# A change to a kernel

A Trainium2 kernel in raw Bass. Each change is traced through the code before it is run; then its result is given, and at the end why.

## The inputs

From the reference program:

~~~python
D_MODEL = 1024
BATCH = 1
SEQ = 512
DEPTH = 2
DEC_BATCH = 8
DEC_SEQ = 8
PAST_LEN = 1024
PAGE_SIZE = 128
N_A_LAYERS = DEPTH // 2
N_B_LAYERS = DEPTH - N_A_LAYERS
D_RNN = D_MODEL
N_LRU_BLOCKS = 8
LRU_BLOCK = D_RNN // N_LRU_BLOCKS
CONV_WIDTH = 4
LRU_C = 8.0
N_HEADS = 8
HEAD_DIM = D_MODEL // (2 * N_HEADS)
V_DIM = 2 * HEAD_DIM
D_FF = 2816
ROPE_THETA = 10000.0
Q_BLOCK = 128
NORM_EPS = 1e-6
N_ADA = 9
kernel_name = "yoco_hawk_diff_attn_macaron_adaln"
~~~

The reference program's inputs, by name, type and shape:

~~~text
x_prompt: float32 [1, 512, 1024]
x_sample: float32 [8, 8, 1024]
c_prompt: float32 [1, 1024]
c_sample: float32 [8, 1024]
state_conv: float32 [1, 8, 3, 1024]
state_h: float32 [1, 8, 1024]
cache_k: float32 [80, 128, 8, 2, 64]
cache_v: float32 [80, 128, 8, 128]
page_table: int32 [8, 8]
ada_w: float32 [2, 1024, 9216]
ada_b: float32 [2, 9216]
norm_g: float32 [2, 3, 1024]
ffn_w_gu: float32 [2, 2, 1024, 5632]
ffn_w_d: float32 [2, 2, 2816, 1024]
a_w_in: float32 [1, 1024, 2048]
a_conv_w: float32 [1, 4, 1024]
a_conv_b: float32 [1, 1024]
a_w_rg: float32 [1, 8, 128, 128]
a_b_rg: float32 [1, 1024]
a_w_ig: float32 [1, 8, 128, 128]
a_b_ig: float32 [1, 1024]
a_lambda: float32 [1, 1024]
a_w_out: float32 [1, 1024, 1024]
kv_ada_w: float32 [1024, 2048]
kv_ada_b: float32 [2048]
kv_norm_g: float32 [1024]
w_kv: float32 [1024, 2048]
b_w_q: float32 [1, 1024, 1024]
b_lambda: float32 [1, 4, 64]
b_subln_g: float32 [1, 128]
b_w_o: float32 [1, 1024, 1024]
final_g: float32 [1024]
~~~

## The kernel

This version passes the check below. Parts that the changes do not touch are left out, as marked.

~~~python
from contextlib import ExitStack
import math
import numpy as np
import concourse.bass as bass
from concourse import mybir
F32 = mybir.dt.float32
F32R = mybir.dt.float32r
I32 = mybir.dt.int32
ALU = mybir.AluOpType
ACT = mybir.ActivationFunctionType
AXX = mybir.AxisListType.X
P = 128
D_MODEL = 1024
SEQ = 512
# ... lines 15 to 18 left out
N_HEADS = 8
HEAD_DIM = 64
# ... lines 21 to 30 left out
T = SEQ + S_TOK
TH = T // 2
PB = SEQ - TH
# ... lines 34 to 82 left out
CREDITS = {"k_out0": 16, "k_out1": 16, "v_out0": 16, "v_out1": 16, "w_done": 2, "w_lo": 2, "s0_free": 2,
           "s1_free": 2,
           "res_tmp": 1, "h_lo": 2,
           "rg_conv": NCV, "rg_scan": 2 * NSC, "rg_gate": NGA, "gates_done": 2, "rope_done": 2, "v_turned": 1,
           "v_ready": 2, "p_ready": 1, "att_ready": 2, "tp_done": 1, "attT_ready": 1, "pv_done": 8, "o_evac": 1,
           "nmx_ready": 1, "kg_done": 2, "ss_full": 1, "sp_ready": 1, "c_ready": 1, "at_done": 1,
           "at_ready": 1, "pvs_done": 1, "os_picked": 1, "os_evac": 1}
def trunk(nc, consts, xT, page_table, ada_w, w_gu, w_d4, w_d6, w_in, w_gate, w_out, w_kv, w_q, w_o, k_cache, v_cache,
# ... lines 91 to 104 left out
    def ffn(layer, which):
# ... lines 106 to 110 left out
        for c, tiles in enumerate(CHUNKS):
# ... lines 112 to 116 left out
            down(src=src, k=tiles, sums=(c == len(CHUNKS) - 1), gate=(tile0 + 8 * chunk0 + 16, 0.5) if c == 0 else None,
                 last=(layer == 1 and which == 1 and c == 3), narrow=True, then_fast=(c < 3), turn_b=(c == 0))
# ... lines 119 to 154 left out
    with ExitStack() as ctx:
# ... lines 156 to 238 left out
        R = region
# ... lines 240 to 251 left out
        oT, ks, vs = R["oT"], R["ks"], R["vs"]
        kh, vh = [R["kh0"], R["kh1"]], [R["vh0"], R["vh1"]]
        q_swapped, q_a, q_b = R["q_swapped"], R["q_a"], R["q_b"]
# ... lines 255 to 260 left out
        ps = ctx.enter_context(nc.psum_tensor("ps", [P, 8, 512], F32))
# ... lines 262 to 292 left out
        def c(name, a=0, b=None):
            at, n = CONST[name]
            return cst[:, at + a:at + (n if b is None else b)]
# ... lines 296 to 301 left out
        sems = {}
# ... lines 303 to 333 left out
        def _(sp):
# ... lines 335 to 341 left out
            def ada_loads(g, half):
# ... lines 343 to 358 left out
                if ADA_ORDER[n][0] in FIRSTS:
                    first = ADA_ORDER[n][0]
                    before = next(s for s in plan if s["kind"] == "norm" and s["u"] == first)
                    if first not in LATE_FIRST and first != 96:
                        sp.wait_ge(sems["w_done"], before["u"] - 4 + CREDITS["w_done"])
# ... lines 364 to 389 left out
            def v_load(b, p):
                page = page_of(b, p, v_cache)
                if b and not (b == 1 and p >= 4):
                    sp.wait_ge(sems["v_used"], N_PAGES * (b - 1) + p + 1)
                to = (vr if b else first_vr)[p]
                sp.dma_start(to[:, :], v_cache[bass.ds(page, 1)].rearrange("o p n -> p (o n)"))\
                    .then_inc(sems[f"v_full{p}"], 16)
            def head_load(h):
# ... lines 398 to 400 left out
                sp.dma_start(kh[j][:, :], kT_out[h, :, 0:SEQ]).then_inc(sems[f"kh_full{j}"], 16)
                sp.dma_start(vh[j][:, :, :], v_prompt[h]).then_inc(sems[f"vh_full{j}"], 16)
            for s in plan:
                u0 = s["u"]
                if s["units"]:
                    for i in range(s.get("loaded", 0) // 2, s["units"] // 2):
                        for j in range(2):
                            unit_load(s["src"], s["row"] + 2 * i + j, u0 + 2 * i + j, j)
                            if s["kind"] == "q" and (i, j) == (1, 0):
                                sp.wait_ge(sems["pt_in"], 16)
                                sp.wait_ge(sems["ada_done"], N_MOD_TILES // 8 - 1)
                                sp.wait_ge(sems["w_done"], u0 + CREDITS["w_done"])
# ... lines 413 to 417 left out
                                sp.dma_start(ks[:, :, :], kT_out[:, :, SEQ:T].rearrange("h p s -> p h s"))\
                                    .then_inc(sems["s_small"], 16)
                                sp.dma_start(vs[:, :, :], v_sample.rearrange("h s e -> s h e"))\
                                    .then_inc(sems["s_small"], 16)
                            if s["kind"] == "rglru":
                                sp.wait_ge(sems["gates_done"], 2 * i + j - 1 + CREDITS["gates_done"])
                                sp.dma_start(gw[j], w_gate[2 * i + j]).then_inc(sems[f"gw_full{j}"], 16)
                if s["kind"] == "q":
# ... lines 426 to 437 stand in the diff
                        v_load(1, p)
                    for g in range(2):
                        k_load(1, g)
                    for n in range(DEC_BATCH):
# ... lines 442 to 447 left out
                        if n + 1 < DEC_BATCH:
                            for p in range(N_PAGES if n else 4):
                                v_load(n + 1, p)
# ... lines 451 to 461 left out
        def _(pe):
            credit(pe, "os_picked", "w_done", "gates_done", "v_turned", "tp_done", "pv_done", "kg_done",
# ... lines 464 to 513 left out
            def first_unit(u, j, norm, sums):
                pe.wait_ge(sems["w_lo"], splits(u) + 1 + CREDITS["w_lo"])
                pe.wait_ge(sems["s0_free"], u + CREDITS["s0_free"])
                pe.wait_ge(sems["s1_free"], u + CREDITS["s1_free"])
                ada_burst(FIRSTS[u])
                last_sums(sums, 1)
                for n in range(2):
                    if n == 1:
                        pe.wait_ge(sems["norm_s"], norm + 1)
                    for k in range(KT):
                        pe.wait_ge(sems["norm_lo"], 16 * norm + 8 * n + k + 1)
                        end = n == 1 and k == KT - 1
                        for t in range(2):
                            mm = part(j, t, n, k, plain_at, KT)
                            if end:
                                mm.then_inc(sems["w_done" if t else "out0_full"], 1)
                ada_turn(FIRSTS[u])
            def first_pair(u, norm, sums, between=None):
# ... lines 532 to 536 left out
                pe.wait_ge(sems["s1_free"], u + CREDITS["s1_free"])
                if sums:
                    last_sums(sums, 1)
                for n in range(2):
                    for m in range(2):
# ... lines 542 to 552 left out
                        for k in range(KT):
                            if m == 0:
                                pe.wait_ge(sems["norm_lo"], 16 * norm + 8 * n + k + 1)
                            for t in range(2):
                                mm = part(m, t, n, k, rhs, KT, bank=m)
                                if k == KT - 1 and n == 1:
                                    mm.then_inc(sems["w_done" if t else "out0_full"], 1)
# ... lines 560 to 567 left out
            def fast_unit(u, f, first):
                def product(i, fresh=False):
                    out = ps[:, (2 if u % 2 else 0) if PRODUCT_BANK[i] is None else PRODUCT_BANK[i], 0:TH]
                    whi, wlo = operand(w_hi, i, u), operand(w_lo, i, u)
                    for k in range(4):
                        high, low = bx[:, PRODUCT_B[i] + k, 0:TH], bx[:, PRODUCT_B[i] + k, TH:T]
                        cols = slice(P * k, P * k + P)
# ... lines 575 to 586 left out
                else:
                    pe.wait_ge(sems["s1_free"], u - 1 + CREDITS["s1_free"])
# ... lines 589 to 591 left out
                    pe.wait_ge(sems["s1_free"], u + CREDITS["s1_free"])
# ... lines 593 to 611 left out
                product(6).then_inc(sems["w_done"], 1)
# ... lines 613 to 617 left out
                pe.wait_ge(sems["s1_free"], u + CREDITS["s1_free"])
# ... lines 619 to 623 left out
                    mm.then_inc(sems["w_done" if n else "half_full"], 1)
# ... lines 625 to 628 left out
                pe.wait_ge(sems["s1_free"], u + CREDITS["s1_free"])
# ... lines 630 to 635 left out
                            mm.then_inc(sems["w_done" if t else "out0_full"], 1)
# ... lines 637 to 666 left out
                pe.wait_ge(sems["s1_free"], u + CREDITS["s1_free"])
                tile_products(j, 1, rhs, 1, k_tiles, None, 0, "w_done", freed)
# ... lines 669 to 679 left out
                pe.wait_ge(sems["s1_free"], u + 1 + CREDITS["s1_free"])
# ... lines 681 to 693 left out
            for s in plan:
# ... lines 695 to 715 left out
                if s["kind"] in ("up", "kv", "q"):
                    after_kv = s["kind"] == "up" and s["rope"] == N_HEADS and s["row"] == 0
                    for m in range(s["units"]):
# ... lines 719 to 724 left out
                        elif s["kind"] == "kv" and m == KT - 1:
                            pe.wait_ge(sems["w_lo"], splits(u) + 1 + CREDITS["w_lo"])
                            pe.wait_ge(sems["s0_free"], u + CREDITS["s0_free"])
                            pe.wait_ge(sems["s1_free"], u + CREDITS["s1_free"])
                            for k in range(KT):
# ... lines 730 to 734 left out
                                mm.then_inc(sems["w_done" if k == KT - 1 else "hh_free"], 1)
# ... lines 736 to 757 left out
                if s["kind"] == "attention":
# ... lines 759 to 836 left out
                    def scores_ahead(t):
                        n, i = t // 4, t % 4
                        if i == 0:
                            pe.wait_ge(sems[f"kh_full{n % 2}"], 16 * (n // 2) + 16)
                        scores(i, n % 2, t)
# ... lines 842 to 846 left out
                    def round_(n, j, more):
                        for i in range(4):
                            t = 4 * n + i
                            if t + 1 < 4 * N_HEADS:
                                scores_ahead(t + 1)
# ... lines 852 to 861 left out
                                sample_turn(n)
                                if more:
                                    page_scores(n + 1, 1)
                            if i >= 2:
                                page_outputs(n, i - 2)
# ... lines 867 to 878 stand in the diff
                    head_sums(N_HEADS - 1)
                    pe.wait_ge(sems["ss_sq"], 1)
                    pe.matmul(ps[:, 4, :], ones, sq_s.rearrange("p h s -> p (h s)"), start=True, stop=True)\
                        .then_inc(sems["ss_sum"], 1)
        @block.scalar
        def _(act):
            credit(act, "rg_gate", "p_ready", "attT_ready", "sp_ready", "at_ready")
            def split_unit(u, j):
                act.wait_ge(sems[f"raw_full{j}"], 16 * (u[0] + 1))
                act.wait_ge(sems["w_done"], u[1] - 1 + CREDITS["w_done"])
                n = width[u[1]]
                act.activation(w_hi[j][:, :, :].rearrange("p k n -> p (k n)")[:, 0:n], raw[j][:, 0:n], ACT.Copy)\
# ... lines 891 to 893 left out
            def high_a11(u, f, first):
                act.wait_ge(sems[f"raw_full{u % 2}"], 16 * (u // 2 + 1))
                if first:
                    act.wait_ge(sems["w_done"], u - 1 + CREDITS["w_done"])
                else:
                    used(f - 1, 1)
                act.activation(operand(w_hi, 0).rearrange("p (k c) -> p k c", c=P), quarter(u % 2, 0, 0), ACT.Copy)\
                   .then_inc(sems["fh_a11"], 1)
            def high_s12(u, f, first):
# ... lines 903 to 905 left out
                act.activation(operands(w_hi, 1), s12, ACT.Copy).then_inc(sems["fh_s12"], 1)
            def high_a12(u, f, first):
                if not first:
                    used(f - 1, 4)
                act.activation(operand(w_hi, 3).rearrange("p (k c) -> p k c", c=P), quarter(u % 2, 0, 1), ACT.Copy)\
                   .then_inc(sems["fh_a12"], 1)
            def high_s34(u, f, first):
                act.wait_ge(sems["f_sum"], 4 * f + 4)
                if first:
                    act.wait_ge(sems["w_done"], u + CREDITS["w_done"])
                else:
                    act.wait_ge(sems["out0_full"], u)
                high = act.activation(operands(w_hi, 4).rearrange("p (a k c) -> p a k c", a=2, c=P), s34_of(u % 2),
                                      ACT.Copy)
                high.then_inc(sems["fh_s34"], 1)
            def high_a22(u, f, first):
                act.wait_ge(sems["w_done"], u - (0 if first else 1) + CREDITS["w_done"])
                act.activation(operand(w_hi, 6, u).rearrange("p (k c) -> p k c", c=P), quarter(u % 2, 1, 1), ACT.Copy)\
                   .then_inc(sems["fh_a22"], 1)
            def turned_hi(n, name):
                act.wait_ge(sems["t_sum"], n)
                row = TURNED[name]
                act.activation(four(bx, row, False), four(bxf, row, True), ACT.Copy).then_inc(sems["t_hi"], 1)
            def split_half(u, j, half):
                if half == 0:
                    act.wait_ge(sems[f"raw_full{j}"], 16 * (u // 2 + 1))
                    act.wait_ge(sems["w_done"], u - 1 + CREDITS["w_done"])
                part = slice(4 * half, 4 * half + 4)
                cols = slice(4 * 256 * half, 4 * 256 * half + 4 * 256)
# ... lines 935 to 947 left out
            def ada_rows(g):
                act.wait_ge(sems["ada_done"], g + 1)
                act.activation(ada_row[g % 2], ps[:, 4 + g % 2, 0:256], ACT.Copy).then_inc(sems["ada_rows"], 1)
# ... lines 951 to 953 left out
            def square_half(st, n):
                act.wait_ge(sems["sq_sum"], 8 * st + KT - 1)
                cols = slice(TH * n, TH * n + TH)
                act.activation(sg[1][:, cols], x[:, KT - 1, cols], ACT.Square).then_inc(sems["sq_last"], 1)
            def statistics(st, n):
                act.wait_ge(sems["sums_full"], 2 * st + n + 1)
                cols = rstd[:, TH * n:TH * n + TH]
# ... lines 961 to 963 left out
                act.activation(cols, cols, ACT.Exp, scale=-0.5).then_inc(sems["rstd_ready"], 1)
            def norm_hi(s, n, k):
                i = 8 * n + k
                wide = PB if n else TH
# ... lines 968 to 971 left out
            def norm_whole(s, n, k):
                i = 8 * n + k
                wide = PB if n else TH
                act.activation(bxf[:, (20 if n else 8) + k, TH:TH + wide], ring[i % 4][:, 0:wide], ACT.Identity,
                               bias=mods[:, s["sh"] + k, 0:1]).then_inc(sems["norm_bf"], 1)
            def norm_first(s, sums, freed):
                act.wait_ge(sems["ada_evac"], s["sh"] // 8 + 1)
                for k in range(KT):
                    if freed and k < KT - 1:
                        act.wait_ge(sems["hh_free"], k + 1)
                    elif freed:
                        act.wait_ge(sems["w_done"], s["u"] + CREDITS["w_done"])
# ... lines 984 to 999 left out
            def pair_hi(u, m, n):
                if n == 0:
                    act.wait_ge(sems["pair_prod"], 2 * ups[u] + m + 1)
                else:
                    act.wait_ge(sems["s1_free"], u + m + 1 + CREDITS["s1_free"])
                act.activation(hn_hi[:, m, TH * n:TH * n + TH], sg[1 - n][:, TH * m:TH * m + TH], ACT.Copy)\
                   .then_inc(sems["h_hi" if n else "pair_hi"], 1)
            def pair_rope(u, m, n):
                kv = u == u_kv
                for t in range(1 if kv else 2):
# ... lines 1010 to 1012 left out
                    else:
                        act.wait_ge(sems["w_done" if t else "out0_full"], count("w_done" if t else "out0_full", u + m + 1))
                        act.wait_ge(sems["pair_rope"], (m if kv else 2 + 2 * m + t) + 1)
                    to, part = (swapped, m) if kv else ((q_swapped, q_a)[m], t)
                    for q in range(4):
                        cp = act.activation(to[32 * q:32 * q + 32, TH * part:TH * part + TH],
                                            ps[32 * (q ^ 1):32 * (q ^ 1) + 32, 2 * t + m, 0:TH], ACT.Copy)
                    cp.then_inc(sems["rope_swap" if n else "pair_swap"], 1)
                if kv:
                    if n == 1:
                        act.wait_ge(sems["w_done"], u + m + 1 + CREDITS["w_done"])
                    act.activation(vraw[m][:, TH * n:TH * n + TH], ps[:, 2 + m, 0:TH], ACT.Copy)\
                       .then_inc(sems["s1_free" if n else "pair_v"], 1)
# ... lines 1026 to 1057 left out
            for at, s in enumerate(plan):
# ... lines 1059 to 1097 left out
                            act.wait_ge(sems["s1_free"], u - 1 + CREDITS["s1_free"])
# ... lines 1099 to 1101 left out
                            act.wait_ge(sems["s1_free"], u + 1 + CREDITS["s1_free"])
                            act.activation(hn_hi[:, 2 * i + j, :], hf[j][:, :], ACT.Copy).then_inc(sems["h_hi"], 1)
                if s["kind"] == "fast":
                    def fast_high(m):
                        act.wait_ge(sems["s1_free"], u0 + m + 1 + CREDITS["s1_free"])
# ... lines 1107 to 1109 left out
                    for m in range(s["units"]):
                        u, f, more = u0 + m, s["fast"] + m, m + 1 < s["units"]
                        bank = 2 if u % 2 else 0
# ... lines 1113 to 1117 left out
                        act.activation(ps[:, 1, 0:TH], ps[:, bank, 0:TH], ACT.Copy).then_inc(sems["f_seed"], 1)
# ... lines 1119 to 1123 left out
                        act.wait_ge(sems["s1_free"], u + CREDITS["s1_free"])
                        act.activation(p5, ps[:, 3, 0:TH], ACT.Copy).then_inc(sems["f_p5"], 1)
# ... lines 1126 to 1139 left out
                if s["kind"] == "down":
                    if "loaded" in s:
                        act.wait_ge(sems["v_used"], N_PAGES * DEC_BATCH)
                    def squares(u, k):
                        act.wait_ge(sems["s0_free"], u + 1 + CREDITS["s0_free"])
                        square(s["stat"], k)
                        if k < KT - 2:
                            act.wait_ge(sems["s1_free"], u + 1 + CREDITS["s1_free"])
                            square(s["stat"], k + 1)
                    for m in range(s["units"]):
# ... lines 1150 to 1156 left out
                        if s.get("turn_b") and m < 2:
                            if m == 0:
                                act.wait_ge(sems["w_done"], u0 + CREDITS["w_done"])
# ... lines 1160 to 1166 left out
                    if s["sums"]:
# ... lines 1168 to 1170 left out
                        act.wait_ge(sems["s1_free"], u0 + s["units"] + CREDITS["s1_free"])
# ... lines 1172 to 1174 left out
                if s["kind"] == "rglru":
# ... lines 1176 to 1183 left out
                    def square_y(n):
                        u = u0 + n
                        act.wait_ge(sems["w_done"], u + 1 + CREDITS["w_done"])
                        act.wait_ge(sems["s1_free"], u + CREDITS["s1_free"])
# ... lines 1188 to 1211 left out
                    def product_hi(n, j):
                        act.wait_ge(sems["rg_scan"], NSC * n + SC["z_sample"] + CREDITS["rg_scan"])
                        act.activation(h_hi[:, n, :], hf[j][:, :], ACT.Copy).then_inc(sems["h_hi"], 1)
# ... lines 1215 to 1239 left out
                if s["kind"] in ("kv", "q"):
# ... lines 1241 to 1248 left out
                    if kv:
                        for j in range(2):
                            act.wait_ge(sems["rope_done"], j + 1 + CREDITS["rope_done"])
# ... lines 1252 to 1254 left out
                    for i in range(1, s["units"] // 2):
                        for j in range(2):
# ... lines 1257 to 1259 left out
                            if kv and 2 * i + j == KT - 1:
                                norm_first(plan[at + 1], 0, True)
                            for t in range(1 if kv else 2):
                                r = s["rope"] + (2 * i + j if kv else 4 * i + 2 * j + t)
# ... lines 1264 to 1269 stand in the diff
                                                        ps[32 * (q ^ 1):32 * (q ^ 1) + 32, 2 * t:2 * t + 2, 0:TH],
                                                        ACT.Copy)
                                cp.then_inc(sems["rope_swap"], 1)
                            if kv:
                                act.wait_ge(sems["w_done"], u + 1 + CREDITS["w_done"])
                                act.wait_ge(sems["v_turned"], 2 * i + j - 1 + CREDITS["v_turned"])
                                act.activation(halves(vraw[j][:, :]), slot(1), ACT.Copy).then_inc(sems["s1_free"], 1)
                            if kv:
                                act.wait_ge(sems["rope_done"], s["rope"] + 2 * i + j + 1 + CREDITS["rope_done"])
# ... lines 1279 to 1282 left out
                if s["kind"] == "attention":
# ... lines 1284 to 1291 left out
                    def turned(i, t):
# ... lines 1293 to 1295 left out
                        act.activation(attT[:, 0:n], ps[:, 6, 0:n], ACT.Copy).then_inc(sems["attT_ready"], 1)
                    def sample_exp(b):
                        act.wait_ge(sems["snmx"], b + 1)
                        act.wait_ge(sems["at_done"], b + CREDITS["at_done"])
                        act.activation(probs[:, 0:PAST_LEN], page_sc, ACT.Exp, bias=nmxs, accum_out=sumss2[:, 0:1])
                        act.activation(probs[:, PAST_LEN:PAST_LEN + S_TOK], new_sc, ACT.Exp, bias=nmxs,
                                       accum_out=sumss2[:, 1:2]).then_inc(sems["sp_ready"], 1)
                    def sample_turned(b):
                        act.wait_ge(sems["at_done"], b + 1 + CREDITS["at_done"])
                        act.wait_ge(sems["pvs_done"], b + CREDITS["pvs_done"])
                        act.activation(aT[:, 0:512], ps[:, 3, :], ACT.Copy)
                        act.activation(aT[0:S_TOK, 512:512 + S_TOK], ps[0:S_TOK, 2, 0:S_TOK], ACT.Copy)\
                           .then_inc(sems["at_ready"], 1)
                    def sample_rows(b):
                        act.wait_ge(sems["pvs_done"], b + 1 + CREDITS["pvs_done"])
                        act.wait_ge(sems["os_picked"], b + CREDITS["os_picked"])
                        act.activation(o_rows, ps[:, 2, 0:256], ACT.Copy).then_inc(sems["os_rows"], 1)
                    def head_square(h):
                        act.wait_ge(sems["o_evac"], h + 1 + CREDITS["o_evac"])
                        act.wait_ge(sems["so_sum"], h)
                        act.activation(o_sq, oT[:, h, 0:SEQ], ACT.Square).then_inc(sems["so_sq"], 1)
                    def head_gain(h):
                        act.wait_ge(sems["so_sum"], h + 1)
                        act.wait_ge(sems["so_n"], h)
                        act.activation(o_rs, ps[:, 1, :], ACT.Ln, scale=1.0 / P, bias=eps_o)\
                           .then_inc(sems["so_ln"], 1)
                        act.wait_ge(sems["so_ln"], h + 1)
                        act.activation(o_rs, o_rs, ACT.Exp, scale=-0.5).then_inc(sems["so_rs"], 1)
                    def head_hi(h):
                        act.wait_ge(sems["kg_done"], 2 * DEC_BATCH + CREDITS["kg_done"])
                        act.wait_ge(sems["so_n"], h + 1)
                        act.activation(h_hi[:, h, 0:SEQ], oT[:, h, 0:SEQ], ACT.Copy).then_inc(sems["h_hi"], 1)
# ... lines 1328 to 1333 stand in the diff
                            if i == 0 and n:
                                sample_rows(n - 1)
                                head_square(n - 1)
                            if i == 1:
                                if n:
                                    head_gain(n - 1)
                                sample_turned(n)
                            if i == 2 and n == 3:
                                split_unit((u0 // 2, u0), 0)
                            if not more:
# ... lines 1344 to 1350 stand in the diff
                    head_square(N_HEADS - 1)
                    head_gain(N_HEADS - 1)
                    act.wait_ge(sems["ss_sum"], 1)
                    act.activation(rs_s.rearrange("p h s -> p (h s)"), ps[:, 4, :], ACT.Ln, scale=1.0 / P, bias=eps_o)\
                       .then_inc(sems["ss_ln"], 1)
                    act.wait_ge(sems["ss_ln"], 1)
                    act.activation(rs_s, rs_s, ACT.Exp, scale=-0.5).then_inc(sems["ss_rs"], 1)
                    head_hi(N_HEADS - 1)
                    act.wait_ge(sems["ss_n"], 1)
                    act.activation(h_hi[:, :, SEQ:T], samples, ACT.Copy).then_inc(sems["ss_hi"], 1)
        @block.vector
        def _(dve):
            credit(dve, "w_lo", "s0_free", "s1_free", "res_tmp", "rg_conv",
                   "rg_scan", "rope_done",
# ... lines 1365 to 1375 left out
            dots = sg[0][:, 0:2 * HEAD_DIM].rearrange("p (a d) -> p a d", a=2)
            dve.tensor_tensor(dots, lp[:, :, 0, :], lp[:, :, 1, :], ALU.mult).then_inc(sems["setup_step"], 1)
            dve.wait_ge(sems["setup_step"], 4)
            dve.tensor_reduce(lam4[:, 0:2], dots, AXX, ALU.add).then_inc(sems["setup_step"], 1)
# ... lines 1380 to 1383 left out
            dve.tensor_scalar(neg_lam, lam4[:, 0:1], -LAM_INIT, None, ALU.add).then_inc(sems["setup_step"], 1)
# ... lines 1385 to 1389 left out
            dve.tensor_scalar(lam4[:, 1:2], lam4[:, 1:2], 1.0, None, ALU.add).then_inc(sems["setup_step"], 1)
# ... lines 1391 to 1401 left out
            dve.scalar_tensor_tensor(row_sign, c("map1"), map_gain[:, 1:2], row_sign, ALU.mult, ALU.add)\
# ... lines 1403 to 1407 left out
            dve.tensor_scalar(z, e, 2.0, None, ALU.add).then_inc(sems["setup_step"], 1)
# ... lines 1409 to 1415 left out
            dve.tensor_scalar(acc, z2, 1.0 / 17, 1.0 / 15, ALU.mult, ALU.add).then_inc(sems["setup_step"], 1)
            dve.wait_ge(sems["setup_step"], 22)
            for i, n in enumerate((13, 11, 9, 7, 5, 3, 1)):
                dve.tensor_tensor(acc, acc, z2, ALU.mult).then_inc(sems["setup_step"], 1)
                dve.wait_ge(sems["setup_step"], 23 + 2 * i)
                dve.tensor_scalar(acc, acc, 1.0 / n, None, ALU.add).then_inc(sems["setup_step"], 1)
# ... lines 1422 to 1426 left out
            dve.scalar_tensor_tensor(acc, acc, 2.0, z, ALU.mult, ALU.add).then_inc(sems["setup_step"], 1)
# ... lines 1428 to 1435 left out
            def split_unit(u, j):
                dve.wait_ge(sems["w_hi"], splits(u) + 1)
                dve.wait_ge(sems["w_done"], u - 1 + CREDITS["w_done"])
# ... lines 1439 to 1456 left out
            def sums_123(u, f):
# ... lines 1458 to 1460 left out
                dve.tensor_tensor(s1, quarter(j, 1, 0), quarter(j, 1, 1), ALU.add).then_inc(sems["f_sum"], 1)
# ... lines 1462 to 1509 left out
            def add_square(st, k):
                dve.wait_ge(sems["sq_full"], 7 * st + k + 1)
                dve.wait_ge(sems["sq_sum"], 8 * st + k + 1)
                dve.tensor_tensor(rstd[:, :], rstd[:, :], sg[k % 2][:, :], ALU.add).then_inc(sems["sq_sum"], 1)
# ... lines 1514 to 1520 left out
            def norm_gain(s, n, k):
                i = 8 * n + k
                cols = slice(TH * n, SEQ if n else TH)
                if "blocks" in s and i >= 4:
                    dve.wait_ge(sems["norm_bf"], 16 * s["ffn"] + i - 3)
                dve.scalar_tensor_tensor(ring[i % 4][:, 0:cols.stop - cols.start], x[:, k, cols], mod_a[:, k, 0:1],
                                         rstd[:, cols], ALU.mult, ALU.mult).then_inc(sems["norm_t"], 1)
            def norm_low(s, n, k):
                i = 8 * n + k
                wide = PB if n else TH
# ... lines 1531 to 1537 left out
            def norm_first(s):
                dve.wait_ge(sems["h_lo"], s["h"] + CREDITS["h_lo"])
                dve.wait_ge(sems["s1_free"], s["u"] - (1 if after_kv(s) else 0) + CREDITS["s1_free"])
# ... lines 1541 to 1550 left out
            def pair_prod(u, m, n):
                if n == 0:
                    dve.wait_ge(sems["pair_gate"], 2 * ups[u] + m + 1)
                else:
                    dve.wait_ge(sems["w_done"], u + m + 1 + CREDITS["w_done"])
                    dve.wait_ge(sems["s0_free"], u + m + 1 + CREDITS["s0_free"])
                both = sg[1 - n][:, TH * m:TH * m + TH]
                dve.tensor_tensor(both, both, ps[:, 2 + m, 0:TH], ALU.mult)\
                   .then_inc(sems["s1_free" if n else "pair_prod"], 1)
            def pair_bank(u, m, n):
                kv = u == u_kv
                for t in range(1 if kv else 2):
                    if n == 0:
                        dve.wait_ge(sems["pair_swap"], (m if kv else 2 + 2 * m + t) + 1)
                    else:
                        dve.wait_ge(sems["rope_swap"], (m if kv else N_HEADS + 2 * m + t) + 1)
                    cols = slice(TH * n, TH * n + TH)
                    out = rk[m][:, cols] if kv else oT[:, 2 * m + t, cols]
                    done = ("s1_free" if t else "s0_free") if n else "pair_bank"
                    dve.scalar_tensor_tensor(out, ps[:, 2 * t + m, 0:TH], 1.0 if kv else HEAD_DIM ** -0.5,
                                             c("cos")[:, cols], ALU.mult, ALU.mult).then_inc(sems[done], 1)
            def pair_turn(u, m, n):
                kv = u == u_kv
                for t in range(1 if kv else 2):
                    half = m if kv else 2 + 2 * m + t
                    whole = m if kv else N_HEADS + 2 * m + t
                    cols = slice(TH * n, TH * n + TH)
                    out = rk[m][:, cols] if kv else oT[:, 2 * m + t, cols]
                    swap, part = (swapped, m) if kv else ((q_swapped, q_a)[m], t)
# ... lines 1580 to 1584 left out
                    if n == 1 and m == 1 and not kv:
                        dve.wait_ge(sems["rope_done"], whole - 1 + CREDITS["rope_done"])
                    dve.scalar_tensor_tensor(b, swap[:, TH * part:TH * part + TH], 1.0 if kv else HEAD_DIM ** -0.5,
                                             c("sin")[:, cols], ALU.mult, ALU.mult)\
                       .then_inc(sems["rope_t2" if n else "pair_t2"], 1)
# ... lines 1590 to 1592 left out
                    else:
                        dve.wait_ge(sems["s1_free" if t else "s0_free"], count("s1_free" if t else "s0_free", u + m + 1))
                        dve.wait_ge(sems["rope_t2"], whole + 1)
                    dve.tensor_tensor(out, out, b, ALU.add).then_inc(sems["rope_done" if n else "pair_rope"], 1)
# ... lines 1597 to 1601 left out
            def norm_second(s):
# ... lines 1603 to 1612 left out
                dve.tensor_tensor(by_kb, by_kb, mods[:, sh:sh + 8, 1:NC_].unsqueeze(3).to_broadcast(
                    [P, KT, DEC_BATCH, DEC_SEQ]), ALU.add).then_inc(sems["norm_sx"], 1)
# ... lines 1615 to 1618 left out
                if "blocks" in s:
                    dve.tensor_tensor(bx[:, 20:24, PB:TH], by_k[:, 0:4, :], bx[:, 12:16, PB:TH].bitcast(F32),
                                      ALU.subtract)
                    dve.tensor_tensor(bx[:, 16:20, TH + PB:T], by_k[:, 4:8, :], bx[:, 16:20, PB:TH].bitcast(F32),
                                      ALU.subtract).then_inc(sems["norm_s"], 1)
                else:
                    dve.tensor_tensor(hh_lo[:, :, SEQ:T], by_k, hh_hi[:, :, SEQ:T].bitcast(F32), ALU.subtract)\
# ... lines 1626 to 1640 left out
            def residual(u, k, t, res, half=None):
                if half:
                    dve.wait_ge(sems["half_full"], half)
                    dve.scalar_tensor_tensor(x[:, k, 0:TH], ps[:, 2 * t, 0:TH], mod_g[:, k, 0:1], x[:, k, 0:TH],
                                             ALU.mult, ALU.add).then_inc(sems["res_half"], 1)
                    dve.wait_ge(sems["w_done"], u + 1 + CREDITS["w_done"])
                else:
                    dve.wait_ge(sems["w_done" if t else "out0_full"], count("w_done" if t else "out0_full", u + 1))
                    dve.scalar_tensor_tensor(x[:, k, 0:TH], ps[:, 2 * t, 0:TH], mod_g[:, k, 0:1], x[:, k, 0:TH],
                                             ALU.mult, ALU.add)
                dve.scalar_tensor_tensor(x[:, k, TH:SEQ], ps[:, 2 * t + 1, 0:PB], mod_g[:, k, 0:1], x[:, k, TH:SEQ],
                                         ALU.mult, ALU.add)
                dve.wait_ge(sems["s0_free" if t else "s1_free"], count("s0_free" if t else "s1_free", u + t))
                dve.tensor_tensor(by_seq(r_tmp), by_seq(ps[:, 2 * t + 1, PB:TH]),
# ... lines 1655 to 1657 left out
                dve.tensor_tensor(x[:, k, SEQ:T], r_tmp, x[:, k, SEQ:T], ALU.add)\
                   .then_inc(sems["s1_free" if t else "s0_free"], 1)
            def rope(u, t, r, scale, out, swap, a, b):
                dve.wait_ge(sems["w_done" if t else "out0_full"], count("w_done" if t else "out0_full", u + 1))
                dve.wait_ge(sems["rope_swap"], r + 1)
                dve.scalar_tensor_tensor(halves(a[:, :]), slot(t), scale, halves(c("cos")), ALU.mult, ALU.mult)\
                   .then_inc(sems["s1_free" if t else "s0_free"], 1)
                dve.scalar_tensor_tensor(b[:, :], swap[:, :], scale, c("sin"), ALU.mult, ALU.mult)\
# ... lines 1666 to 1671 stand in the diff
                dve.wait_ge(sems[f"v_out{j}"], 32 * (m // 2) + CREDITS[f"v_out{j}"])
                dve.tensor_copy(vt[j][:, :], ps[:, 6, :])
                dve.tensor_copy(vts[j][:, :], ps[0:S_TOK, 7, 0:P]).then_inc(sems["v_ready"], 1)
            gates_set = 0
            for at, s in enumerate(plan):
# ... lines 1677 to 1687 left out
                if s["kind"] == "final":
                    for n in range(2):
                        cols = slice(TH * n, TH * n + TH)
                        dve.wait_ge(sems["rstd_ready"], 2 * s["stat"] - 1 + n)
                        for k in range(KT):
                            dve.scalar_tensor_tensor(y[:, k, cols], x[:, k, cols], c("final_g")[:, k:k + 1],
                                                     rstd[:, cols], ALU.mult, ALU.mult).then_inc(sems["y_ready"], 1)
                if s["kind"] == "up":
# ... lines 1696 to 1699 left out
                    for i in range(1 if u0 in pairs else 0, s["units"] // 2):
                        for j in range(2):
# ... lines 1702 to 1706 left out
                            dve.wait_ge(sems["w_done"], u + 1 + CREDITS["w_done"])
                            dve.wait_ge(sems["s0_free"], u + 1 + CREDITS["s0_free"])
                            dve.wait_ge(sems["h_lo"], h - 1 + CREDITS["h_lo"])
                            dve.tensor_tensor(halves(hf[j][:, :]), halves(sg[j][:, :]), slot(1), ALU.mult)\
                               .then_inc(sems["s1_free"], 1)
# ... lines 1712 to 1716 left out
                if s["kind"] == "fast":
                    def product_first(m):
                        u, f = u0 + m, s["fast"] + m
                        dve.wait_ge(sems["w_done"], u + 1 + CREDITS["w_done"])
                        dve.wait_ge(sems["f_gate1"], f + 1)
                        dve.tensor_tensor(hf[m % 2][:, 0:TH], gate1, ps[:, 2 if u % 2 else 0, 0:TH], ALU.mult)\
                           .then_inc(sems["s1_free"], 1)
# ... lines 1724 to 1729 left out
                    for m in range(s["units"]):
                        u, f, more = u0 + m, s["fast"] + m, m + 1 < s["units"]
                        bank = 2 if u % 2 else 0
# ... lines 1733 to 1740 left out
                        dve.tensor_tensor(ps[:, 3, 0:TH], ps[:, bank, 0:TH], p5, ALU.add).then_inc(sems["f_u4"], 1)
# ... lines 1742 to 1748 left out
                        dve.tensor_tensor(c22, ps[:, bank, 0:TH], p5, ALU.add).then_inc(sems["f_c22"], 1)
# ... lines 1750 to 1792 left out
                if s["kind"] == "rglru":
# ... lines 1794 to 1826 left out
                    def gelu(n, j):
                        u = u0 + n
                        dve.wait_ge(sems["rg_gelu"], NGE * n + GE["gelu_tanh"])
                        dve.scalar_tensor_tensor(halves(gy[j][:, 0:T]), halves(gt[:, 0:T]), 1.0, slot(1), ALU.add,
                                                 ALU.mult).then_inc(sems["s1_free"], 1)
                        dve.wait_ge(sems["s1_free"], u + 1 + CREDITS["s1_free"])
# ... lines 1833 to 1852 left out
                    def product(n, j):
# ... lines 1854 to 1860 left out
                        dve.scalar_tensor_tensor(hf[j][:, 0:SEQ], hs[:, 0:SEQ], 0.5, gy[j][:, 0:SEQ], ALU.mult,
                                                     ALU.mult).then_inc(sems["rg_scan"], 1)
                        dve.scalar_tensor_tensor(by_seq(hf[j][:, SEQ:T]), seq_cols(hs, S0, DEC_SEQ), 0.5,
                                                     by_seq(gy[j][:, SEQ:T]), ALU.mult, ALU.mult)\
# ... lines 1865 to 1886 left out
                if s["kind"] in ("kv", "q"):
# ... lines 1888 to 1897 left out
                    for i in range(1, s["units"] // 2):
                        for j in range(2):
# ... lines 1900 to 1902 left out
                            if kv:
# ... lines 1904 to 1908 left out
                                rope(u, 0, s["rope"] + m, 1.0, rk[j][:, :], swapped, rope_a, rope_b)
                                if m:
                                    copy_v(m - 1)
                                if m == KT - 1:
                                    copy_v(m)
# ... lines 1914 to 1920 stand in the diff
                        n = P * (i + 1)
                        dve.wait_ge(sems["sc_full"], t + 1)
                        dve.tensor_tensor(ps[:, 4:6, P * i:P * i + P], ps[:, 4:6, P * i:P * i + P], causal,
                                          ALU.add).then_inc(sems["masked"], 1)
                        dve.wait_ge(sems["masked"], t + 1)
                        dve.wait_ge(sems["nmx_ready"], t + CREDITS["nmx_ready"])
                        dve.wait_ge(sems["p_ready"], t + CREDITS["p_ready"])
                        dve.tensor_reduce(nmx, ps[:, 4:6, 0:n], AXX, ALU.max, negate=True)\
                           .then_inc(sems["nmx_ready"], 1)
                    def differ(i, t):
# ... lines 1931 to 1942 left out
                        dve.scalar_tensor_tensor(att[:, 0:n], pp[i % 2][:, 1, 0:n], rsum[:, 1:2], att[:, 0:n],
                                                 ALU.mult, ALU.add).then_inc(sems["att_ready"], 1)
                    def head_out(h):
                        dve.wait_ge(sems["pv_done"], 4 * h + 4 + CREDITS["pv_done"])
                        dve.tensor_copy(oT[:, h, 0:SEQ], ps[:, 7, :]).then_inc(sems["o_evac"], 1)
                    def sample_mask(b):
                        dve.wait_ge(sems["ss_full"], b + 1 + CREDITS["ss_full"])
                        dve.wait_ge(sems["sp_ready"], b + CREDITS["sp_ready"])
                        dve.tensor_tensor(new_sc, ps[:, 6, 0:S_TOK], c("smask")[:, bass.ds(S_TOK * b, S_TOK)], ALU.add)\
# ... lines 1952 to 1960 left out
                    def sample_coef(b):
                        dve.wait_ge(sems["sp_ready"], b + 1 + CREDITS["sp_ready"])
                        dve.tensor_tensor(sumss, sumss2[:, 0:1], sumss2[:, 1:2], ALU.add).then_inc(sems["srs"], 1)
                        dve.wait_ge(sems["srs"], 3 * b + 1)
                        dve.reciprocal(rss, sumss).then_inc(sems["srs"], 1)
                        dve.wait_ge(sems["srs"], 3 * b + 2)
                        dve.tensor_tensor(coef, rss, row_sign, ALU.mult).then_inc(sems["srs"], 1)
                        dve.wait_ge(sems["srs"], 3 * b + 3)
                        dve.wait_ge(sems["at_done"], b + CREDITS["at_done"])
                        dve.tensor_scalar(cmat, c("comb"), coef, None, ALU.mult).then_inc(sems["c_ready"], 1)
                    def sample_out(b):
                        dve.wait_ge(sems["os_picked"], b + 1 + CREDITS["os_picked"])
                        dve.tensor_copy(oT[:, :, bass.ds(SEQ + DEC_SEQ * b, DEC_SEQ)],
                                        ps[:, 3, 0:S_TOK].rearrange("p (h s) -> p h s", h=N_HEADS))\
                           .then_inc(sems["os_evac"], 1)
                    def head_norm(h):
                        dve.wait_ge(sems["so_rs"], h + 1)
                        dve.wait_ge(sems["o_evac"], h + 1 + CREDITS["o_evac"])
                        dve.scalar_tensor_tensor(oT[:, h, 0:SEQ], oT[:, h, 0:SEQ], gain_o, o_rs, ALU.mult,
                                                 ALU.mult).then_inc(sems["so_n"], 1)
                    def round_(n, more):
                        for i in range(4):
                            if i == 2 and more:
                                sample_mask(n + 1)
                            differ(i, 4 * n + i)
                            if i == 0 and n:
                                head_out(n - 1)
                            if i < 3:
# ... lines 1989 to 1994 stand in the diff
                            maximum(0, 4 * n + 4)
                            sample_coef(n + 1)
                        if n:
# ... lines 1998 to 2007 stand in the diff
                    sample_out(DEC_BATCH - 1)
                    dve.wait_ge(sems["os_evac"], DEC_BATCH + CREDITS["os_evac"])
                    dve.tensor_tensor(sq_s, samples, samples, ALU.mult).then_inc(sems["ss_sq"], 1)
                    head_norm(N_HEADS - 1)
# ... lines 2012 to 2015 left out
                    dve.tensor_tensor(h_lo[:, :, SEQ:T], samples, h_hi[:, :, SEQ:T].bitcast(F32), ALU.subtract)\
                       .then_inc(sems["ss_lo"], 1)
        @block.gpsimd
        def _(pool):
            credit(pool, "h_lo")
            def pair_lo(u, h, m, n):
# ... lines 2022 to 2025 left out
                cols = slice(TH * n, TH * n + TH)
                low = pool.tensor_tensor(hn_lo[:, m, cols], sg[1 - n][:, TH * m:TH * m + TH],
                                         hn_hi[:, m, cols].bitcast(F32), ALU.subtract)
# ... lines 2029 to 2034 left out
            for s in plan:
# ... lines 2036 to 2051 left out
                if s["kind"] == "attention":
                    pool.wait_ge(sems["qbd_zero"], 1)
                    pool.wait_ge(sems["rope_done"], 2 * N_HEADS + CREDITS["rope_done"])
# ... lines 2055 to 2068 left out
def constants():
# ... lines 2070 to 2075 left out
    out["cos"] = np.tile(np.cos(ang), (4, 1))
    out["sin"] = np.tile(np.concatenate([-np.sin(ang), np.sin(ang)]), (2, 1))
# ... lines 2078 to 2098 left out
        both = np.stack([w.reshape(k // P, P, n // P, P) for w in (wa, wb)], axis=3)
# ... lines 2100 to 2157 left out
~~~

## The check

Each version is built for the chip and then run in the instruction-level simulator with its race detector on. The run must end, and the outputs must be finite and agree with the reference within bounds. A version can fail by a data race, a semaphore race, a deadlock, NaN or inf, wrong values, a read of memory that it has not written, or a refusal by the build. The simulator fills memory that was never written with NaN and refuses most reads of bytes that still belong to an earlier tile. The race detector takes semaphore waits and drains, with what follows from them, as order. Queue order serves between TensorE's matmuls and transposes, except in the row-tile case below; on another engine it does not order a compute instruction's write after an earlier compute instruction's read, whatever the distance. It also counts as data races, when nothing orders them, two engines on one PSUM bank and 32-partition quadrant, reads included; two matmuls from different row tiles of one tiling mode into one bank and quadrant; and two Pool instructions in which different Q7 cores both read or both write the same 16 partitions, the cores being counted from each operand's start partition. A wait on an engine's compute instruction covers its earlier compute instructions. Most reads of SBUF or PSUM bytes last written under another tensor's name are refused, padding included.

## Change 1, to the kernel above

~~~diff
--- before.py
+++ after.py
@@ -426,12 +426,11 @@
                     for p in range(4, N_PAGES):
                         sp.wait_ge(sems["w_lo"], splits(u0 + 3 + (p - 4) // 2) + CREDITS["w_lo"])
                         v_load(0, p)
-                    for p in range(4):
-                        sp.wait_ge(sems["hq_free"], 2 + 2 * (p // 2))
-                        v_load(0, p)
                     sp.wait_ge(sems["hq_free"], 6)
                     for h in range(2):
                         head_load(h)
+                    for p in range(4):
+                        v_load(0, p)
                 if s["kind"] == "attention":
                     sp.wait_ge(sems["w_done"], u0 + CREDITS["w_done"])
                     for p in range(4, N_PAGES):
@@ -867,12 +866,13 @@
                             weigh(n, i, j, t)
                     pe.wait_ge(sems["w_done"], u0 + CREDITS["w_done"])
                     pe.wait_ge(sems["ada_evac"], N_MOD_TILES // 8 - 1)
+                    pe.wait_ge(sems["rope_done"], N_HEADS + 1 + CREDITS["rope_done"])
+                    scores_ahead(0)
                     pe.wait_ge(sems["rope_done"], 2 * N_HEADS + CREDITS["rope_done"])
                     pe.wait_ge(sems["s_small"], 32)
                     for g in range(2):
                         page_scores(0, g)
                     new_scores(0, 0)
-                    scores_ahead(0)
                     for n in range(N_HEADS):
                         round_(n, n % 2, n < N_HEADS - 1)
                     pick(N_HEADS - 1)
@@ -1264,6 +1264,16 @@
                                 full = "w_done" if t else "out0_full"
                                 act.wait_ge(sems[full], count(full, u + 1))
                                 act.wait_ge(sems["rope_done"], r + CREDITS["rope_done"])
+                                if r == 2 * N_HEADS - 1:
+                                    for cols, bank, n in ((slice(SEQ, T), 3, PB), (slice(0, TH), 2, 0), (slice(TH, SEQ), 3, 0)):
+                                        for q in range(4):
+                                            wide = cols.stop - cols.start
+                                            cp = act.activation(q_swapped[32 * q:32 * q + 32, cols],
+                                                                ps[32 * (q ^ 1):32 * (q ^ 1) + 32, bank, n:n + wide],
+                                                                ACT.Copy)
+                                        if bank == 3:
+                                            cp.then_inc(sems["rope_swap"], 1)
+                                    continue
                                 for q in range(4):
                                     to = swapped if kv else q_swapped
                                     cp = act.activation(halves(to[32 * q:32 * q + 32, :]),
@@ -1328,6 +1338,8 @@
                     def round_(n, more):
                         for i in range(4):
                             exps(i, 4 * n + i)
+                            if (n, i) == (0, 0):
+                                sample_exp(0)
                             if i == 3 and more:
                                 sample_exp(n + 1)
                             turned(i, 4 * n + i)
@@ -1344,7 +1356,6 @@
                                 for h in ((), (0, 1, 2), (3, 4), (5, 6))[i]:
                                     head_hi(h)
                     act.preload_act_table_set("natural_log_exp_and_others")
-                    sample_exp(0)
                     for n in range(N_HEADS):
                         round_(n, n < N_HEADS - 1)
                     sample_rows(DEC_BATCH - 1)
@@ -1666,6 +1677,24 @@
                    .then_inc(sems["rope_t2"], 1)
                 dve.wait_ge(sems["rope_t2"], r + 1)
                 dve.tensor_tensor(out, a[:, :], b[:, :], ALU.add).then_inc(sems["rope_done"], 1)
+            def rope_last(u, r, scale, out, swap, a, b):
+                dve.wait_ge(sems["w_done"], u + 1 + CREDITS["w_done"])
+                dve.wait_ge(sems["rope_swap"], r + 1)
+                new = slice(SEQ, T)
+                dve.scalar_tensor_tensor(a[:, new], ps[:, 3, PB:TH], scale, c("cos")[:, new], ALU.mult, ALU.mult)
+                dve.scalar_tensor_tensor(b[:, new], swap[:, new], scale, c("sin")[:, new], ALU.mult, ALU.mult)\
+                   .then_inc(sems["rope_t2"], 1)
+                dve.wait_ge(sems["rope_t2"], r + 1)
+                dve.tensor_tensor(out[:, new], a[:, new], b[:, new], ALU.add).then_inc(sems["rope_done"], 1)
+                for bank, cols in ((2, slice(0, TH)), (3, slice(TH, SEQ))):
+                    last = dve.scalar_tensor_tensor(a[:, cols], ps[:, bank, 0:cols.stop - cols.start], scale,
+                                                    c("cos")[:, cols], ALU.mult, ALU.mult)
+                last.then_inc(sems["s1_free"], 1)
+                dve.wait_ge(sems["rope_swap"], r + 2)
+                dve.scalar_tensor_tensor(b[:, 0:SEQ], swap[:, 0:SEQ], scale, c("sin")[:, 0:SEQ], ALU.mult, ALU.mult)\
+                   .then_inc(sems["rope_t2"], 1)
+                dve.wait_ge(sems["rope_t2"], r + 2)
+                dve.tensor_tensor(out[:, 0:SEQ], a[:, 0:SEQ], b[:, 0:SEQ], ALU.add)
             def copy_v(m):
                 j = m % 2
                 dve.wait_ge(sems["v_turned"], m + 1 + CREDITS["v_turned"])
@@ -1914,7 +1943,10 @@
                             else:
                                 for t in range(2):
                                     h = 4 * i + 2 * j + t
-                                    rope(u, t, s["rope"] + h, HEAD_DIM ** -0.5, oT[:, h, :], q_swapped, q_a, q_b)
+                                    if h == N_HEADS - 1:
+                                        rope_last(u, s["rope"] + h, HEAD_DIM ** -0.5, oT[:, h, :], q_swapped, q_a, q_b)
+                                    else:
+                                        rope(u, t, s["rope"] + h, HEAD_DIM ** -0.5, oT[:, h, :], q_swapped, q_a, q_b)
                 if s["kind"] == "attention":
                     causal = c("causal").unsqueeze(1).to_broadcast([P, 2, P])
                     def maximum(i, t):
@@ -1989,6 +2021,8 @@
                                 maximum(i + 1, 4 * n + i + 1)
                             if i == 0 and n:
                                 sample_out(n - 1)
+                            if i == 0 and n == 0:
+                                sample_coef(0)
                             if i == 2 and more:
                                 sample_max(n + 1)
                         if more:
@@ -1998,10 +2032,9 @@
                             head_norm(n - 1)
                         if n == 3:
                             split_unit(u0, 0)
+                    maximum(0, 0)
                     sample_mask(0)
                     sample_max(0)
-                    sample_coef(0)
-                    maximum(0, 0)
                     for n in range(N_HEADS):
                         round_(n, n < N_HEADS - 1)
                     head_out(N_HEADS - 1)
~~~

### Trace

1. The hunks in order.
   - SP: the loads `v_load(0, p)` for p 0..3 move after the two `head_load`s and drop their waits on `hq_free` (2, 2, 4, 4).
   - PE: `scores_ahead(0)` moves ahead of the page scores, behind `rope_done >= N_HEADS + 1 + 2`. It touches `sc_full` and banks 4 and 5.
   - ACT, q swap: for r = 15 the copy is cut into three column groups from banks 3, 2, 3, with two increments of `rope_swap`.
   - ACT, attention: `sample_exp(0)` moves to after `exps(0, 0)`.
   - DVE: new `rope_last`, using `q_a`, `q_b`, `q_swapped`, `rope_t2`, `rope_done`, `s1_free` and banks 2 and 3.
   - DVE: head 7 calls `rope_last`.
   - DVE: `sample_coef(0)` moves into round 0 at i = 0, and `maximum(0, 0)` moves ahead of `sample_mask(0)`.

2. SP hunk. Do the removed waits leave a load unguarded? The new order has `sp.wait_ge(sems["hq_free"], 6)` before all four loads. A value of 6 implies 2 and 4, so the SP queue issues these DMAs only after the stronger wait. Pages 4..7 still load first with their own `w_lo` waits. This closes.

3. PE hunk. With the credit of 2, the first wait asks `rope_done >= 11`, which is nine ropes: eight kv ropes and q rope 8, head 0. `scores_ahead(0)` takes t = 0, n = 0, so it waits `kh_full0 >= 16` and scores head 0. The `ada_evac` wait precedes it, which covers the last evacuation path of banks 4 and 5. The body of `scores` is left out, so nothing more is claimed there.

4. ACT swap, geometry. T = 512 + 64 = 576, TH = 288, PB = 224. The guard `r == 2 * N_HEADS - 1` is r = 15, met at i = 1, j = 1, t = 1, so `slot(1)` is banks 2 and 3. Group 1 copies 64 columns from bank 3 at 224:288 to columns 512:576. Group 2 copies 288 from bank 2 to 0:288. Group 3 copies 224 from bank 3 at 0 to 288:512. The three cover all 576 columns with the same `q ^ 1` quadrant swap. Values and shapes agree with the former copy.

5. ACT swap, increments. With `rope_swap` at 15 beforehand, group 1's last copy raises it to 16. Group 2 raises nothing, as its bank is 2. Group 3 raises it to 17. The ACT waits ahead of the groups are `full` and `rope_done >= 15 + 2`, both passed before group 1. Between group 1 and group 3 ACT waits on nothing.

6. DVE `rope_last`, r = 15. It waits `w_done`, then `dve.wait_ge(sems["rope_swap"], r + 1)`, which is 16, met by group 1 alone. The next instruction reads `ps[:, 3, PB:TH]` over all 128 partitions. Is anything else on bank 3 then? ACT's group 3 reads `ps[32 * (q ^ 1):..., 3, 0:224]` for all four quadrants. DVE's read is ordered after group 1 only, and group 3 is not ordered after any DVE instruction of `rope_last`. The columns are disjoint, but the unit that counts is bank and quadrant.

7. Does that matter for two reads? The Trainium skill's page "PSUM — Partial Sum Buffer" says that ScalarE and VectorE accesses to one bank and 32-partition quadrant at once raise a collision, reads against reads and disjoint columns included. The check counts the same as a data race. Thus DVE's first product and ACT's group 3 are an unordered pair on bank 3 in every quadrant.

8. A second pair. The loop `for bank, cols in ((2, slice(0, TH)), (3, slice(TH, SEQ)))` reads bank 2 and bank 3 0:224 before `dve.wait_ge(sems["rope_swap"], r + 2)`. The waits in between are only `rope_t2 >= 16`, DVE's own increment. So bank 2 is read against ACT group 2 and bank 3 against group 3, again without order. The former `rope` waited for the increment that ended the whole swap before its product with cos, which kept the two engines apart.

9. SBUF side of `rope_last`. Does writing `a[:, new]` follow the previous rope's reads of `q_a`? ACT's wait `rope_done >= 17` covers ropes 0..14, and DVE waits on ACT's `rope_swap`, so the order holds through the semaphores. The add on `new` waits `rope_t2 >= 16`, covering both products; the second add waits 17. `b[:, 0:SEQ]` and `b[:, new]` are disjoint. All operands are legal, with one PSUM input per instruction.

10. The last add on `out[:, 0:SEQ]` increments nothing, while `rope_done` reaches 18 at the sample part. PE's `rope_done >= 18` therefore no longer covers the prompt columns of head 7, nor DVE's reads of banks 2 and 3. Head 7 is scored from t = 28, after many DVE increments that follow the add in that queue, so its values are covered. Whether `page_scores` writes bank 2 or 3 early is in left-out lines.

11. Attention order, checked for a cycle. DVE: `maximum(0, 0)` needs `sc_full >= 1`, given by PE's first scores; then `sample_mask(0)` needs `ss_full` from `new_scores(0, 0)`. ACT: `exps(0, 0)` needs the first maximum, then `sample_exp(0)` needs `snmx >= 1` from `sample_max(0)`, which DVE issues before round 0. DVE's `differ(0, 0)` follows `exps(0, 0)`, and `sample_coef(0)` follows `sample_exp(0)`. No printed wait points backwards, so no deadlock shows.

12. Weighing. The bank 3 pair of steps 6 and 7 lacks order on every schedule, and the bank 2 pair of step 8 joins it. Both precede attention, so they are met before any doubt about `page_scores`. A detector working from semaphores should report ScalarE against VectorE on PSUM bank 3 in the last q head. The forecast is a data race.

Verdict before the run: it fails with a data race (chance of passing: 4 in 100).

### Result

The version failed with a data race.

~~~text
PsumBankConflict: PSUM bank conflict (core 0): DVE READ(ps) and the earlier Activation READ(ps) both use PSUM bank 3, partitions 0-31, and nothing orders them: the earlier instruction is Activation instruction #1142 and engine DVE is only synchronized with Activation instructions through #1136.
Prior Instruction I-23114 : ACT Activation out=[dt.float32@q_swapped_set+18720:[[576, 32], [1, 224]]] in=[dt.float32@ps_set+1536:[[4096, 32], [1, 224]], 0, 1, 0] func=ActivationFunctionType.Copy 
Current Instruction I-28044 : DVE TensorScalarPtr wait:S[s_rope_swap]>=16 out=[dt.float32@q_a_set+512:[[576, 128], [1, 64]]] in=[dt.float32@ps_set+1760:[[4096, 128], [1, 64]], 0.125, dt.float32@cst_set+1679:[[3023, 128], [1, 64]]] op0=AluOpType.mult reverse0=False op1=AluOpType.mult reverse1=False apply_transpose=False is_tensor_scalar_addr=False is_scalar_tensor_tensor=True is_tensor_tensor_scan=False negate_second_output=False 
~~~

## Trying a fix

Steps 6 to 8 found it. ACT #1142, reading bank 3 columns 0:224, is group 3; DVE's read at +1760 is `ps[:, 3, PB:TH]`, synchronized only through #1136 by `rope_swap` at 16. A repair must finish bank 3's copies before 16, bank 2's before DVE's prompt products.

~~~diff
--- before.py
+++ after.py
@@ -1266,5 +1266,5 @@
                                 act.wait_ge(sems["rope_done"], r + CREDITS["rope_done"])
                                 if r == 2 * N_HEADS - 1:
-                                    for cols, bank, n in ((slice(SEQ, T), 3, PB), (slice(0, TH), 2, 0), (slice(TH, SEQ), 3, 0)):
+                                    for cols, bank, n in ((slice(SEQ, T), 3, PB), (slice(TH, SEQ), 3, 0), (slice(0, TH), 2, 0)):
                                         for q in range(4):
                                             wide = cols.stop - cols.start
@@ -1272,5 +1272,5 @@
                                                                 ps[32 * (q ^ 1):32 * (q ^ 1) + 32, bank, n:n + wide],
                                                                 ACT.Copy)
-                                        if bank == 3:
+                                        if n == 0:
                                             cp.then_inc(sems["rope_swap"], 1)
                                     continue
@@ -1687,9 +1687,9 @@
                 dve.wait_ge(sems["rope_t2"], r + 1)
                 dve.tensor_tensor(out[:, new], a[:, new], b[:, new], ALU.add).then_inc(sems["rope_done"], 1)
+                dve.wait_ge(sems["rope_swap"], r + 2)
                 for bank, cols in ((2, slice(0, TH)), (3, slice(TH, SEQ))):
                     last = dve.scalar_tensor_tensor(a[:, cols], ps[:, bank, 0:cols.stop - cols.start], scale,
                                                     c("cos")[:, cols], ALU.mult, ALU.mult)
                 last.then_inc(sems["s1_free"], 1)
-                dve.wait_ge(sems["rope_swap"], r + 2)
                 dve.scalar_tensor_tensor(b[:, 0:SEQ], swap[:, 0:SEQ], scale, c("sin")[:, 0:SEQ], ALU.mult, ALU.mult)\
                    .then_inc(sems["rope_t2"], 1)
~~~

The value 16 now covers both bank 3 copies, so DVE's sample product can meet only ACT's bank 2 copy. The value 17 covers bank 2 before the prompt products. Both counts are unchanged and ACT waits on nothing new, so no cycle arises. What remains is `rope_done` at 18 before the prompt reads of banks 2 and 3: the left-out `page_scores` likely uses banks 0 and 1, but a hidden race there, or through reused SBUF, is possible. Chance of passing: 77 in 100.

The patched version passed the check.

The pass confirms that finishing both bank 3 copies before 16, and waiting for 17 ahead of the prompt products, cures the fault; the patched version was not run on a chip. "A repair must finish bank 3's copies before 16" is too strong: ACT could instead hold its third group until DVE's sample read is done. The overlap of the 224-column copy with DVE's sample part is given up. The banks of `page_scores` were a guess at left-out lines.

## Why change 1 failed

Two engines on one PSUM bank and quadrant need a semaphore between them, reads and disjoint columns included. The rule is the check's, and the PSUM page's, which reports such ScalarE and VectorE reads raising `PSUM_COLLISION` with mostly wrong data, so a chip is exposed whenever they overlap in time. Before the change, `rope_swap` rose only after the last copy, and both DVE products waited for it.

The trace in hindsight. The forecast of a data race was right, by the right cause. Steps 6 and 7 decided it. Step 8's pairs, bank 2 against group 2 and bank 3 against group 3, are not named by the message; the patched version orders the bank 3 pair by raising 16 only after both bank 3 copies, and the bank 2 pair by moving the `r + 2` wait. Steps 3 and 10 leave `scores` and `page_scores` to left-out lines. The patched version still raises `rope_done` to 18 at the sample part, so its pass answers step 10's doubt for the check only.

To carry over. When one copy out of PSUM is split into pieces with an early semaphore increment, check each later piece against the reader that the early increment releases, by bank and 32-partition quadrant rather than by columns, two reads included.
